# A change to a kernel

A Trainium2 kernel in Tile. Each change is traced through the code before it is run; then its result is given, and at the end why.

## The inputs

From the reference program:

~~~python
D_MODEL = 2048
BATCH = 1
SEQ = 256
DEPTH = 1
N_BRANCH = 4
BRANCH_WIDTH = 512
GLA_HEADS = 4
GLA_DK = 64
GLA_DV = 128
GLA_LOWRANK = 16
GLA_NORMALIZER = 16.0
GLA_CHUNK = 64
LRU_WIDTH = 512
LRU_BLOCKS = 4
LRU_BLOCK_DIM = LRU_WIDTH // LRU_BLOCKS
LRU_CONV = 4
LRU_C = 8.0
NSA_HEADS = 4
NSA_DH = 128
NSA_CMP_LEN = 32
NSA_CMP_STRIDE = 16
NSA_SEL_BLOCK = 64
NSA_SEL_TOPK = 16
NSA_WINDOW = 512
NSA_QBLOCK = 128
RWKV_HEADS = 8
RWKV_DH = 64
RWKV_WIDTH = RWKV_HEADS * RWKV_DH
RWKV_W_LORA = 96
RWKV_A_LORA = 96
RWKV_G_LORA = 256
RWKV_SPLITS = (RWKV_WIDTH, RWKV_WIDTH, RWKV_WIDTH, RWKV_W_LORA, RWKV_A_LORA, RWKV_G_LORA)
RWKV_IN = sum(RWKV_SPLITS)
NUM_BUCKETS = 32
MAX_DISTANCE = 128
D_FF = 5632
FFN_CONV = 3
IN_SPLITS = (
    GLA_HEADS * GLA_DK, GLA_HEADS * GLA_DK, GLA_HEADS * GLA_DV, GLA_HEADS * GLA_DV, GLA_LOWRANK,
    LRU_WIDTH, LRU_WIDTH,
    NSA_HEADS * NSA_DH, 6 * NSA_DH, 3 * NSA_HEADS,
    RWKV_IN,
    N_BRANCH * D_MODEL,
)
NEG_BIG = 1e9
~~~

The reference program's inputs, by name, type and shape:

~~~text
x: float32 [1, 256, 2048]
rel_bias: float32 [32, 4]
attn_norm: float32 [1, 2048]
ffn_norm: float32 [1, 2048]
w_in: float32 [1, 2048, 14044]
gla_w_gk: float32 [1, 16, 256]
gla_b_gk: float32 [1, 256]
gla_out_norm: float32 [1, 128]
lru_conv_w: float32 [1, 4, 512]
lru_conv_b: float32 [1, 512]
lru_w_a: float32 [1, 4, 128, 128]
lru_b_a: float32 [1, 512]
lru_w_i: float32 [1, 4, 128, 128]
lru_b_i: float32 [1, 512]
lru_lambda: float32 [1, 512]
nsa_cmp_pos: float32 [1, 32, 128]
nsa_cmp_k1: float32 [1, 4096, 128]
nsa_cmp_k2: float32 [1, 128, 128]
nsa_cmp_v1: float32 [1, 4096, 128]
nsa_cmp_v2: float32 [1, 128, 128]
nsa_q_norm: float32 [1, 128]
nsa_k_norm: float32 [1, 128]
rwkv_mu: float32 [1, 1984]
rwkv_w0: float32 [1, 512]
rwkv_w_lora: float32 [1, 96, 512]
rwkv_a0: float32 [1, 512]
rwkv_a_lora: float32 [1, 96, 512]
rwkv_g_lora: float32 [1, 256, 512]
rwkv_k_k: float32 [1, 512]
rwkv_k_a: float32 [1, 512]
rwkv_r_k: float32 [1, 8, 64]
rwkv_ln_w: float32 [1, 512]
rwkv_ln_b: float32 [1, 512]
w_branch: float32 [1, 4, 512, 2048]
w_out: float32 [1, 2048, 2048]
ffn_up: float32 [1, 2048, 11264]
ffn_conv_w: float32 [1, 3, 11264]
ffn_conv_b: float32 [1, 11264]
ffn_down: float32 [1, 5632, 2048]
~~~

## The kernel

This version passes the check below. Parts that the changes do not touch are left out, as marked.

~~~python
import math
from contextlib import contextmanager
import numpy as np
import concourse.bacc as bacc
import concourse.bass as bass
import concourse.tile as tile
from concourse import mybir
from concourse.bass_utils import run_bass_kernel_spmd
F32 = mybir.dt.float32
F32R = mybir.dt.float32r
U8 = mybir.dt.uint8
AF = mybir.ActivationFunctionType
ALU = mybir.AluOpType
MULT, ADD, SUB = ALU.mult, ALU.add, ALU.subtract
S = 256
D = 2048
P = 128
NB = 4
DFF = 5632
NEG = -1.0e30
C1 = -0.5 * math.exp(-0.5)
OFF = {}
# ... lines 23 to 31 left out
IN_TOTAL = _o
OFF["pad"] = (IN_TOTAL, 36)
FEAT_GROUPS = (
# ... lines 35 to 47 left out
WIDE = ("r", "gv", "nv")
FFN_PARTS = ((0, 8), (8, 15), (15, 22))
FEAT_W = {n: sum(OFF[m][1] for m in ms) for n, ms in FEAT_GROUPS}
PRM = {}
# ... lines 52 to 59 left out
NPRM = _o
CST = {}
# ... lines 62 to 68 left out
NCST = _o
def _t5_bucket(n):
    n = np.maximum(n, 0)
    nf = np.maximum(n, 1).astype(np.float32)
    large = 16 + (np.log(nf / np.float32(16)) / np.float32(math.log(128 / 16)) * np.float32(16)).astype(np.int32)
    large = np.minimum(large, 31)
    return np.where(n < 16, n, large)
def _constants():
    c = np.zeros((P, NCST), np.float32)
    def put(name, a, rows=slice(0, P)):
        o, w = CST[name]
        c[rows, o:o + w] = a
    p = np.arange(P)
    put("ident", np.eye(P))
# ... lines 83 to 118 left out
def _chunks(w):
    k, n = w.shape
    b = 1024 // n
    return np.ascontiguousarray(w.reshape(k // (b * P), b, P, n).transpose(0, 2, 1, 3)).reshape(k // (b * P), P, b * n)
def _halves(w):
    return _chunks(np.concatenate([w[:, o:o + 256] for o in range(0, w.shape[1], 256)], 0))
def _wide(w):
    return _chunks(np.concatenate([w[:, o:o + 512] for o in range(0, w.shape[1], 512)], 0))
# ... lines 127 to 144 left out
    def put(name, vec):
        o, w = PRM[name]
        prm[:, o:o + w] = np.reshape(vec, (w, P)).T
# ... lines 148 to 197 left out
class Kern:
    def __init__(self, tc, A, pools):
        self.tc, self.nc, self.A = tc, tc.nc, A
        self.pools = pools
        self.nt = 0
    @contextmanager
    def at(self, band):
        tc = self.tc
        old = tc.cur_priority
        tc.cur_priority = self.bands.get(band, BAND[band])
        yield
        self.bands[band] = tc.cur_priority
        tc.cur_priority = old
    def sb(self, tag, shape, dt=F32, name=None):
        self.nt += 1
        return self.pools["m"].tile(list(shape), dt, tag=tag, bufs=BUFS[tag], name=f"{name or tag}_{self.nt}")
    def m4(self, name, a=4):
        t = self.sb("m4", [P, 1024], F32, name)
        return t.rearrange("p (a b) -> p a b", a=a)
    def ft(self, name, a=4):
        t = self.sb("ft", [P, 1024], F32, name)
        return t.rearrange("p (a b) -> p a b", a=a)
    def m2(self, name, a=2):
        t = self.sb("m2", [P, 512], F32, name)
        return t.rearrange("p (a b) -> p a b", a=a)
    def m1(self, name, a=4):
        t = self.sb("m1", [P, 256], F32, name)
        return t.rearrange("p (a b) -> p a b", a=a)
    def ps(self, name="mp"):
        self.nt += 1
        return self.pools["mp"].tile([P, 512], F32, tag="mp", name=f"{name}_{self.nt}")
    def sm(self, shape, name="sm"):
        self.nt += 1
        return self.pools["sm"].tile(list(shape), F32, tag=f"sm{self.nt}", bufs=1, name=f"{name}_{self.nt}")
    def col(self, name, j=0, n=1):
        o = PRM[name][0]
        return self.prm[:, o + j:o + j + n]
    def cst(self, name, rows=slice(0, P)):
        if name in self.plain:
            return self.plain[name]
        o, w = CST[name]
        return self.cstt[rows, o:o + w]
    def act(self, out, in_, func, scale=1.0, bias=0.0, **kw):
        return self.nc.scalar.activation(out, in_, func, bias=bias, scale=scale, **kw)
    def stt(self, out, in0, scalar, in1, op0, op1):
        return self.nc.vector.scalar_tensor_tensor(out, in0, scalar, in1, op0=op0, op1=op1)
    def tt(self, out, a, b, op, eng=None):
        return (eng or self.nc.vector).tensor_tensor(out, a, b, op=op)
    def ts(self, out, a, s1, s2, op0, op1=None, eng=None):
        if op1 is None:
            return (eng or self.nc.vector).tensor_scalar(out, a, s1, None, op0=op0)
        return (eng or self.nc.vector).tensor_scalar(out, a, s1, s2, op0=op0, op1=op1)
    def mm(self, out, lhsT, rhs, start=True, stop=True, **kw):
        return self.nc.tensor.matmul(out, lhsT, rhs, start=start, stop=stop, **kw)
    def stream(self, arr, c0, width, nblk):
        nc = self.nc
        nb, ns = 1024 // width, 512 // width
        for d in range(0, nblk, nb):
# ... lines 256 to 259 left out
            raw = self.pools["w"].tile([P, 1024], F32, tag="raw", bufs=BUFS["raw"], name=f"raw_{self.nt}")
            src = arr[c0 + d // nb]
            if self.first:
                with self.at("load"):
                    nc.sync.dma_start(raw[:, 0:512], src[:, 0:512])
                    nc.sync.dma_start(self.prm, self.A["prm"])
                self.extras.pop(0)()
                with self.at("load"):
                    nc.sync.dma_start(raw[:, 512:1024], src[:, 512:1024])
                self.first = False
            else:
                with self.at("load"):
                    nc.sync.dma_start(raw, src)
            for b in range(2):
                with self.at("split"):
                    self.nt += 1
                    wh = self.pools["w"].tile([P, 512], F32R, tag="wh", bufs=BUFS["wh"], name=f"wh_{self.nt}")
                    wl = self.pools["w"].tile([P, 512], F32R, tag="wl", bufs=BUFS["wl"], name=f"wl_{self.nt}")
                    rb = raw[:, b * 512:(b + 1) * 512]
                    nc.scalar.copy(wh, rb)
                    nc.vector.tensor_tensor(wl, rb, wh.bitcast(F32), op=SUB)
                for o in range(0, 512, width):
                    yield wh[:, o:o + width], wl[:, o:o + width]
    def acc(self):
        self.nt += 1
        t = self.pools["acc"].tile([P, 1024], F32, tag="acc", bufs=2, name=f"acc_{self.nt}")
        return t.rearrange("p (q h t) -> p q h t", q=2, h=2)
    def group_A(self, blocks, nblk, xk, cols=((0, 128), (128, 128)), tiles=None, one=False):
        ps = None
        if tiles is None:
            ps = self.acc()
            tiles = [ps[:, q] for q in range(2)]
        with self.at("big"):
            for kk in range(nblk):
                wh, wl = next(blocks)
                x = xk(kk).rearrange("p h (a i) -> p h i a", a=2)
                for q, (o, w) in enumerate(cols):
                    out = tiles[q][0:w].rearrange("p h (i a) -> p h i a", a=2)
                    m = self.mm(out[:, 0] if one else out, wh[:, o:o + w], x[:, 0] if one else x, start=(kk == 0), stop=False,
                                skip_group_check=True)
                    if self.pin:
                        self.tc.keep_in_program_order(m)
                        self.pin = False
                    if one:
                        self.mm(out[:, 0], wh[:, o:o + w], x[:, 1], start=False, stop=False, skip_group_check=True)
                    self.mm(out[:, 0 if one else 1], wl[:, o:o + w], x[:, 0], start=False, stop=(kk == nblk - 1), skip_group_check=True)
        return [t.rearrange("p h (i a) -> p h a i", a=2) for t in tiles] if ps is None else ps.rearrange(
            "p q h (i a) -> p q h a i", a=2)
    def group_B(self, blocks, nblk, xk, width):
        v = self.acc().rearrange("p q h t -> p q (h t)")
        with self.at("big"):
            for kk in range(nblk):
                wh, wl = (t.rearrange("p (a i) -> p i a", a=2) for t in next(blocks))
                x = xk(kk)
                for tt in range(2):
                    ss = slice(tt * P, tt * P + P)
                    for pi, (a, b) in enumerate(((0, wh), (0, wl), (1, wh))):
                        m = self.mm(v[:, tt, 0:width].rearrange("p (i a) -> p i a", a=2), x[:, a, ss], b, start=(kk == 0 and pi == 0),
                                    stop=(kk == nblk - 1 and pi == 2), skip_group_check=True)
                        if self.pin:
                            self.tc.keep_in_program_order(m)
                            self.pin = False
        return v[:, :, 0:width].rearrange("p t (i a) -> p t a i", a=2)
    def by_half(self, t):
        return t.rearrange("p q (a i) -> p q a i", a=2)
    def fold(self, dst, ps, rows=P):
        dst = self.by_half(dst)
        self.nc.scalar.copy(dst, ps[0:rows, :, 0])
        self.tt(dst, dst, ps[0:rows, :, 1], ADD)
    def pair(self, tag, name):
        return self.sb(tag, [P, 2, 2, 256], F32R, name)
    def split(self, tag, src, name):
        hi, lo = (self.sb(tag, list(src.shape), F32R, name) for _ in range(2))
        self.nc.scalar.copy(hi, src)
        self.tt(lo, src, hi.bitcast(F32), SUB)
        return hi, lo
    def mm3(self, out, a, b, start=True, stop=True):
        for i, (x, y) in enumerate(((0, 0), (0, 1), (1, 0))):
            self.mm(out, a[x], b[y], start=(start and i == 0), stop=(stop and i == 2))
    def hilo(self, src, scale=1.0, names="x", tag="hh"):
        res = []
        for g in range(2):
            t, v = self.pair(tag, names), src[:, 2 * g:2 * g + 2, :]
            self.act(t[:, :, 0, :], v, AF.Copy, scale=scale)
            self.stt(t[:, :, 1, :], v, scale, t[:, :, 0, :].bitcast(F32), MULT, SUB)
            res.append(t)
        return res
    def norm_split(self, src, gname, k0, dst):
        for a in range(src.shape[1]):
            gn = self.col(gname, k0 + a)
            self.act(dst[:, a, 0, :], src[:, a, :], AF.Copy, scale=gn)
            self.stt(dst[:, a, 1, :], src[:, a, :], gn, dst[:, a, 0, :].bitcast(F32), MULT, SUB)
    def norm_sum(self, src, acc=None):
        nc = self.nc
        sq = self.sb("th", [P, 4, 256], F32, "sq")
        self.act(sq, src, AF.Square)
        g = nc.gpsimd
        self.tt(sq[:, 0:2, :], sq[:, 0:2, :], sq[:, 2:4, :], ADD, g)
        red = self.m1("red", 1)[:, 0, :]
        self.tt(red, sq[:, 0, :], sq[:, 1, :], ADD, g)
        if acc is not None:
            self.tt(red, red, acc, ADD, g)
        return red
    def norm_tok(self):
        nc = self.nc
        ss = self.sm([P, 2, 2], "sstok")
        for n, t in enumerate(self.xtok):
            self.tc.keep_in_program_order(self.act(t, t, AF.Square, accum_out=ss[:, n // 2, n % 2:n % 2 + 1]))
        self.rtok = self.sm([P, 2], "rstok")
        nc.vector.tensor_reduce(self.rtok, ss, axis=mybir.AxisListType.X, op=ADD)
        self.act(self.rtok, self.rtok, AF.Sqrt, scale=1.0 / D, bias=self.cst("eps6"))
        nc.vector.reciprocal(self.rtok, self.rtok)
        self.hrtok = self.sm([P, 2], "hrstok")
        self.ts(self.hrtok, self.rtok, 0.5, None, MULT)
        d = self.m1("rsd", 2)
        for tt in range(2):
            self.ts(d[:, tt, :], self.cst("ident"), self.rtok[:, tt:tt + 1], None, MULT)
        ps = self.ps("ss")
        with self.at("big"):
            self.mm(ps[:, 0:256], self.cst("ones"), d.rearrange("p a t -> p (a t)"))
        rs = self.pools["c"].tile([P, 256], F32, tag="rs", bufs=1, name=f"rs_{self.nt}")
        nc.scalar.copy(rs, ps[:, 0:256])
        self.rs = rs
        self.rs4 = rs.unsqueeze(1).broadcast_to([P, 4, 256])
    def norm_fin(self, red):
        nc = self.nc
        ps = self.ps("ss")
        with self.at("big"):
            self.mm(ps[:, 0:256], self.cst("ones"), red)
        rs = self.pools["c"].tile([P, 256], F32, tag="rs", bufs=1, name=f"rs_{self.nt}")
        rt = self.m1("rt", 1)
        self.act(rt[:, 0, :], ps[:, 0:256], AF.Sqrt, scale=1.0 / D, bias=self.cst("eps6"))
        nc.vector.reciprocal(rs, rt[:, 0, :])
        self.rs = rs
        self.rs4 = rs.unsqueeze(1).broadcast_to([P, 4, 256])
    def scaled(self, t, ps, rows=P):
        self.fold(t, ps, rows)
        self.tt(t, t, self.rs4[0:rows, 0:t.shape[1], :], MULT)
    def feat(self, name, hk):
        arr = self.A["wf_" + name]
        w = FEAT_W[name]
        if name in ("gv", "nv"):
            return self.group_B(self.stream(arr, 0, w, 16), 16, hk, w)
        if name in ("lg", "gqk", "gg", "nkv", "nq"):
            F = self.ft(name)
        else:
            with self.at("evac"):
                F = self.sb("th", [P, 4, 256], F32, "F")
        if name == "r":
            tiles = [self.ps("r").rearrange("p (h t) -> p h t", h=2) for _ in range(4)]
            tiles = self.group_A(self.stream(arr, 0, w, 16), 16, hk, cols=[(128 * q, 128) for q in range(4)], tiles=tiles)
            for q in range(4):
# ... lines 412 to 415 left out
        for h in range(2):
            if name == "misc" and h == 0:
                ps = self.group_A(blocks, 16, hk, cols=((0, 124), (124, 96)))
                with self.at("evac"):
                    for q, rows in ((0, 124), (1, 96)):
                        self.scaled(F[0:rows, q:q + 1, :], ps[:, q:q + 1], rows)
            else:
                ps = self.group_A(blocks, 16, hk)
# ... lines 424 to 427 left out
    def setup(self):
        nc, A = self.nc, self.A
        self.bands = {}
        self.extras = []
        self.first = True
        self.chunk = 0
        self.loras = []
        self.pin = False
        c = self.pools["c"]
        with self.at("load"):
# ... lines 438 to 442 left out
        with self.at("load"):
            self.prm = c.tile([P, NPRM], F32, name="prm")
        xg, hl = [], []
        def piece(i):
            g, h = i // 2, i % 2
            if h == 0:
                xg.append(self.sb("mg", [P, 4, 256], F32, "xin"))
            hl.append(self.pair("hh", "h"))
            sl = slice(2 * h, 2 * h + 2)
            with self.at("load"):
                for n in ((0, 1), (1, 2)) if i == 0 else ((0, 2),):
                    nc.sync.dma_start(xg[g][:, 2 * h + n[0]:2 * h + n[1], :], A["xT"][:, 2 * i + n[0]:2 * i + n[1], :])
            with self.at("split"):
                self.norm_split(xg[g][:, sl, :], "attn_g", 2 * i, hl[i])
        self.extras = [lambda i=i: piece(i) for i in range(8)]
        self.every = 1
        self.hl = hl
        ones, eps = c.tile([P, P], F32, name="ones"), c.tile([P, 1], F32, name="eps")
# ... lines 461 to 463 left out
        def consts():
            self.cstt = c.tile([P, NCST], F32, name="cstt")
            self.load_after(self.hl[7][0:1, 1, 1, 0:1], self.cstt, A["cst"])
        def tokens():
            self.xtok = []
            for n in range(4):
                t = self.sb("m4", [P, 1024], F32, "xtok")
                with self.at("load"):
                    self.tc.keep_in_program_order(nc.sync.dma_start(t, A["x"][n]))
                self.xtok.append(t)
        self.consts, self.tokens = consts, tokens
    def shift_evac(self, dst, ps, mu0, n, rows=P):
        for j in range(n):
            m, om = self.col("mu", mu0 + j), self.omu[:, mu0 + j:mu0 + j + 1]
            self.act(dst[0:rows, j, :], ps[0:rows, j, :], AF.Identity, scale=om[0:rows])
            self.stt(dst[0:rows, j, 1:], ps[0:rows, j, :255], m[0:rows], dst[0:rows, j, 1:], MULT, ADD)
    def rwkv_in(self, name, ps):
        if name == "r":
# ... lines 482 to 502 left out
    def load_after(self, dep, dst, src):
        d = dst[0:1]
        while len(d.shape) > 2:
            d = d[:, 0]
        with self.at("load"):
            self.nc.gpsimd.tensor_copy(d[:, 0:1], dep)
            self.nc.sync.dma_start(dst, src)
    def lora_load(self, name, dep):
        t = self.sb("mg", [P, 2, 512], F32, name)
        self.load_after(dep[0:1, 0, 0:1], t, self.A[name].rearrange("p (a n) -> p a n", a=2))
        self.loras.append(t)
    def masks_load(self, dep):
        c, nc = self.pools["c"], self.nc
        self.gm = c.tile([P, 6, 64], U8, name="gm")
        self.hst = c.tile([P, 4, P], F32R, name="hst")
        gmf = self.m2("gmf", 8)[:, 0:6, :]
        hs = self.m2("hstf", 4)
        self.load_after(dep[0:1, 0, 0:1], gmf, self.A["gmask"].rearrange("p (l t) -> p l t", l=6))
        self.load_after(dep[0:1, 0, 0:1], hs, self.A["hst"].rearrange("p (j t) -> p j t", j=4))
        with self.at("mix"):
            nc.gpsimd.tensor_copy(self.gm, gmf)
            nc.vector.tensor_copy(self.hst, hs)
    def rwkv_lora(self):
# ... lines 526 to 534 left out
        f2 = lambda t: t.rearrange("p a t -> p (a t)")
        lora = [t.rearrange("p (a n) -> p a n", a=2) for t in self.split("mg", f2(lora), "lora")]
        for src, idx, bias, dst in ((tw, 0, hw0, thw), (self.rw_xa, 1, ha0, tha)):
            src = self.split("m1", src[0:96, 0, :], "ls")
            for jp in range(2):
                ps = self.ps("lora")
                for q in range(2):
                    j = 2 * jp + q
                    self.mm3(ps[:, q * 256:q * 256 + 256], [t[0:96, idx, j * 128:(j + 1) * 128] for t in lora], src)
                    self.act(dst[:, j, :], ps[:, q * 256:q * 256 + 256], AF.Tanh, scale=0.5, bias=bias[:, j:j + 1])
        self.rw_tha = tha
# ... lines 546 to 552 left out
        self.act(self.eneg, b, AF.Exp, scale=-1.0)
        sg = self.m2("sg")
        self.act(sg, self.rw_xg, AF.Tanh, scale=0.5)
        self.ts(sg, sg, 0.5, 0.5, MULT, ADD)
        gl = [t.rearrange("p (a n) -> p a n", a=2) for t in self.split("mg", f2(gl), "gl")]
        sg = [t.rearrange("p (a n) -> p a n", a=2) for t in self.split("m2", f2(sg), "sg")]
        self.rw_g = self.m4("rw_g")
        for jp in range(2):
            ps = self.ps("gl")
            for q in range(2):
                j = 2 * jp + q
                for kk in range(2):
                    self.mm3(ps[:, q * 256:q * 256 + 256], [t[:, kk, j * 128:(j + 1) * 128] for t in gl], [t[:, kk, :] for t in sg],
                             start=(kk == 0), stop=(kk == 1))
            nc.scalar.copy(self.rw_g[:, 2 * jp:2 * jp + 2, :], ps.rearrange("p (q t) -> p q t", q=2))
    def head_norm(self, sq4, sel, pre, post):
        nc = self.nc
        ps = self.ps("hn")
        for j in range(4):
            self.mm(ps[32 * j:32 * j + 32, 0:256], sel, sq4[:, j, :], tile_position=(0, 32 * j))
        st = self.m1("st", 1)[:, 0, :]
        pre(st, ps[:, 0:256])
        for t in range(2):
            nc.vector.reciprocal(st[:, t * P:(t + 1) * P], st[:, t * P:(t + 1) * P])
        ih = self.sb("m1", [P, 256], F32R, "ih")
        il = self.sb("m1", [P, 256], F32R, "il")
        nc.scalar.copy(ih, st)
        self.tt(il, st, ih.bitcast(F32), SUB)
        for jp in range(2):
            pb = self.ps("hb")
# ... lines 583 to 595 left out
        def pre(out, ps):
            self.ts(out, ps, 1e-24, None, ALU.max)
            self.act(out, out, AF.Sqrt)
        def post(jp, pb):
            self.tt(kk[:, 2 * jp:2 * jp + 2, :], kk[:, 2 * jp:2 * jp + 2, :], pb, MULT)
# ... lines 601 to 618 left out
    def rwkv_ops(self, c):
# ... lines 620 to 622 left out
        T = {}
# ... lines 624 to 627 left out
        self.tt(bk[:, :, 1, :], v(self.rw_k2), v(self.eneg), MULT)
        nc.scalar.copy(bk[64:128, :, 2, :], bk[64:128, :, 0, :])
        self.stt(ar[:, :, 0, 1:], self.rw_kk[:, :, c * 64 + 1:c * 64 + 64], -1.0, self.ein[:, :, c * 64:c * 64 + 63], MULT, MULT)
        self.act(ar[:, :, 0, 0:1], self.rw_kk[:, :, c * 64:c * 64 + 1], AF.Copy, scale=-1.0)
# ... lines 632 to 634 left out
    def flat(self, t):
        return t.rearrange("p j s -> p (j s)")
    def rwkv_blocks(self, Ts):
        nc = self.nc
        H = (slice(0, 64), slice(64, 128))
        n = self.m4("N", 16)
        nd = self.pools["d"].tile([16, P, 64], F32, name="n_rows")
        zd = self.pools["d"].tile([2, 2, 16, 2, 32, 16], F32, name="z_rows")
# ... lines 643 to 651 left out
        nb = self.sb("mg", [P, 32, 32], F32, "N32")
        zb = self.m2("Z32", 32)
        tmp = self.m1("ztmp", 1)[:, 0, :]
        nc.sync.dma_start(self.flat(zb), self.A["z0"])
# ... lines 656 to 673 left out
    def rwkv_corners(self):
# ... lines 675 to 678 left out
        ps1 = self.ps("P").rearrange("p (u s) -> p u s", u=16)
        pp = self.m2("pp", 16)
        lo, hi = slice(0, 32), slice(32, 64)
        for u in range(16):
# ... lines 683 to 686 left out
        ps2 = self.ps("ZP").rearrange("p (u s) -> p u s", u=16)
        for o, eng in ((0, nc.scalar.copy), (64, nc.vector.tensor_copy)):
            r = slice(o, o + 32)
            eng(pp[r], ps1[r])
            for u in range(16):
                self.mm(ps2[r, u, :], y[r, u, lo], pp[r, u, :], tile_position=(o, o))
            eng(z[r, :, hi], ps2[r])
        self.rw_z = z
    def rwkv_pre(self, c, T):
# ... lines 696 to 698 left out
        H = (slice(0, 64), slice(64, 128))
# ... lines 700 to 712 left out
        T["z"], T["mt"] = self.rw_z[:, 4 * c:4 * c + 4, :], mt
        uv = self.sb("m2", [P, 4, 2, 64], F32, "uv")
        nc.gpsimd.memset(uv[0:64, :, 0, :], 0.0)
        nc.gpsimd.memset(uv[64:128, :, 1, :], 0.0)
# ... lines 717 to 724 left out
        if c < 3:
            ec = self.rw_ec[:, :, c:c + 1]
            ht = self.sb("m4", [P, 4, 3, 64], F32, "ht")
            self.tt(ht[:, :, 0:2, :].rearrange("p j a s -> p j (a s)"), bk[:, :, 0:2, :].rearrange("p j a s -> p j (a s)"),
                    ec.broadcast_to([P, 4, 128]), MULT)
            nc.scalar.copy(ht[64:128, :, 2, :], ht[64:128, :, 0, :])
            tk = self.sb("m2", [P, 2, 4, 64], F32, "tk")
            pt = [self.ps("TK")[:, 0:256].rearrange("p (j d) -> p j d", j=4) for _ in range(2)]
            for j in range(4):
# ... lines 734 to 738 left out
            for par in range(2):
                nc.scalar.copy(tk[:, par], pt[par])
            T["tk"] = tk
        return T
    def rwkv_chain(self, c, T, st):
        nc = self.nc
        H = (slice(0, 64), slice(64, 128))
# ... lines 746 to 749 left out
        for j, par, h in heads:
            self.mm(ps[h, j, :], mt[:, par, j, 0:64], uv[:, j, par, :], start=(j == 0), stop=(st is None), skip_group_check=True)
        if st is not None:
            for j, par, h in heads:
                self.mm(ps[h, j, :], ar[h, j, 0, :], st[h, j, :], start=False, stop=True, skip_group_check=True)
        g = self.m1("G")
        nc.scalar.copy(g, ps)
        ps = g4("U")
        for j in range(4):
            for h in H:
                self.mm(ps[h, j, :], z[h, j, :], g[h, j, :])
        nc.vector.tensor_copy(uv[0:64, :, 0, :], ps[0:64])
        nc.scalar.copy(uv[64:128, :, 1, :], ps[64:128])
        new = None
        if c < 3:
            tk = T["tk"]
            ps = g4("S")
            for j in range(4):
                for par in range(2):
                    self.mm(ps[H[par], j, :], tk[:, par, j, :], uv[:, j, par, :])
            new = self.sb("st", [P, 4, 64], F32, "st")
            if st is None:
                nc.vector.tensor_copy(new, ps)
            else:
                sd = self.m1("sd")
                ec = self.rw_ec[:, :, c:c + 1]
                self.tt(sd, st, ec.broadcast_to([P, 4, 64]), MULT)
                self.tt(new, sd, ps, ADD)
        ps = g4("Yo")
        for j, par, h in heads:
            self.mm(ps[h, j, :], uv[:, j, par, :], mt[:, par, j, 64:128], start=(j == 0), stop=(st is None), skip_group_check=True)
        if st is not None:
            for j, par, h in heads:
                self.mm(ps[h, j, :], st[h, j, :], ar[h, j, 1, :], start=False, stop=True, skip_group_check=True)
        nc.scalar.copy(self.rw_y[:, :, c * 64:c * 64 + 64], ps)
        return new
    def rwkv_post(self):
        nc = self.nc
        y = self.rw_y
        bd = self.sb("bdr", [P, P], F32R, "bd")
        nc.vector.tensor_copy(bd, self.cst("bd1"))
        def head_sums(name, pair):
            ps = self.ps(name)
            for q in range(2):
                for i in range(2):
                    self.mm(ps[:, q * 256:(q + 1) * 256], bd, pair[:, q, i, :], start=(i == 0), stop=(i == 1))
            return ps.rearrange("p (q t) -> p q t", q=2)
# ... lines 797 to 802 left out
        def pre(out, ps):
            self.act(out, ps, AF.Sqrt, scale=1.0 / 64, bias=self.cst("epsln"))
        def post(jp, pb):
            for q in range(2):
                j = 2 * jp + q
                self.stt(yc[:, j, :], yc[:, j, :], self.col("ln_w", j), pb[:, q, :], MULT, MULT)
# ... lines 809 to 819 left out
    def rwkv_head(self):
        self.rwkv_kk()
        self.rw_ec = self.sm([P, 4, 4], "ec")
        self.nc.vector.tensor_copy(self.rw_ec, self.ein[:, :, 63:256:64])
        self.rw_T = [self.rwkv_ops(c) for c in range(4)]
        self.rwkv_blocks(self.rw_T)
    def rwkv(self):
        Ts = self.rw_T
        self.rw_y = self.m4("rw_y")
        self.rwkv_pre(0, Ts[0])
        st = None
        for c in range(4):
            if c < 3:
                self.rwkv_pre(c + 1, Ts[c + 1])
            st = self.rwkv_chain(c, Ts[c], st)
        return self.rwkv_post()
    def gelu2(self, out, x, tmp):
        self.act(tmp, x, AF.Square)
        self.ts(tmp, tmp, 0.044715, 1.0, MULT, ADD)
        self.tt(tmp, tmp, x, MULT)
        self.act(tmp, tmp, AF.Tanh, scale=math.sqrt(2.0 / math.pi))
        self.stt(out, tmp, 1.0, x, ADD, MULT)
    def lru_in(self, name, ps):
        if name == "lx":
            xc = self.ft("xc")
            for j in range(4):
                self.act(xc[:, j, :], ps[:, j, :], AF.Identity, scale=self.col("conv_w", 12 + j), bias=self.col("conv_b", j))
                for k in (2, 1, 0):
                    d = 3 - k
                    self.stt(xc[:, j, d:], ps[:, j, :S - d], self.col("conv_w", 4 * k + j), xc[:, j, d:], MULT, ADD)
            self.lr_xc = xc
        else:
            self.lr_g = ps
# ... lines 853 to 908 left out
    def gla_in(self, name, ps):
        nc = self.nc
        if name == "gqk":
            self.ts(ps[:, 0:2, :], ps[:, 0:2, :], 0.125, None, MULT)
            self.gl_qk = ps
        elif name == "gv":
            v = self.ft("glv", 2)
            for tt in range(2):
                self.act(self.by_half(v)[:, tt], ps[:, tt], AF.Copy, scale=self.rtok[:, tt:tt + 1])
            self.gl_v = v
        else:
            self.gl_g = ps
    def gla_decay(self):
# ... lines 922 to 925 left out
        for j in range(2):
            m = self.mm(ps[:, j * 256:(j + 1) * 256], sw[96:112, 0, j * 128:(j + 1) * 128], self.pk[96:112, :],
                        tile_position=(96, 0))
            if j == 0:
                self.tc.keep_in_program_order(m)
        z, l = self.m2("gz"), self.m2("gl")
        for j in range(2):
            self.act(z[:, j, :], ps[:, j * 256:(j + 1) * 256], AF.Identity, bias=self.col("b_gk", j))
# ... lines 934 to 936 left out
        self.stt(l, z, 0.0, l, ALU.min, SUB)
        b = self.m2("gb")
        for j in range(2):
            nc.vector.tensor_tensor_scan(b[:, j, :], self.cst("ones")[:, 0:1].broadcast_to([P, 256]), l[:, j, :], 0.0, op0=MULT, op1=ADD)
        self.gl_b = b
    def pinned(self, fn):
        mm = self.mm
        def one(*a, **kw):
            return self.tc.keep_in_program_order(mm(*a, **kw))
        self.mm = one
        res = fn()
        self.mm = mm
        self.pin = True
        return res
    def gla(self):
        nc = self.nc
        H = (slice(0, 64), slice(64, 128))
# ... lines 954 to 956 left out
        self.stt(self.gl_g, t, 1.0, self.gl_g, ADD, MULT)
        st = [self.m1("gst", 4) for _ in range(2)]
        idb = self.cst("eye64").unsqueeze(1).broadcast_to([P, 4, 64])
        def scores(Q, K):
            out = [self.ps("gs")[:, 0:256].rearrange("p (a t) -> p a t", a=4) for _ in range(2)]
            for j in range(2):
                for tl in range(2):
                    for odd in range(2):
                        for par in range(2):
                            o = odd ^ par
                            sl = slice(tl * 128 + 64 * o, tl * 128 + 64 * o + 64)
                            self.mm(out[par][H[o], 2 * j + tl, :], K[H[par], j, sl], Q[H[par], j, sl])
            return out
        def operands(lv):
            m = 1 << lv
            bv = b.rearrange("p j (n m) -> p (j n) m", m=2 * m)
            e = self.m2("ge")
            ev = e.rearrange("p j (n m) -> p (j n) m", m=2 * m)
            self.tt(ev, bv, bv[:, :, m - 1:m].broadcast_to([P, 256 // m, 2 * m]), SUB)
            self.act(e, e, AF.Abs)
            self.act(e, e, AF.Exp, scale=-1.0 / 16)
            qe = self.m4("qe")
            self.tt(qe.rearrange("p (a j) t -> p a j t", a=2), qk.rearrange("p (a j) t -> p a j t", a=2),
                    e.unsqueeze(1).broadcast_to([P, 2, 2, 256]), MULT)
            return qe
        qes = [operands(0)]
        ps = self.pinned(lambda: scores(qk[:, 0:2, :], qk[:, 2:4, :]))
        for par in range(2):
            self.tt(st[par], ps[par], idb, MULT)
        qes.append(operands(1))
        blk, st = st, [self.m2("gst", 4) for _ in range(2)]
        for par in range(2):
            nc.gpsimd.memset(st[par][64:128, :, 0:64], 0.0)
        sx = self.m2("gsx", 4)
        for _ in range(2):
            yield
        for lv in range(8):
# ... lines 994 to 997 left out
            if lv == 6:
                py = [self.ps("gy")[0:64, 0:256].rearrange("p (a t) -> p a t", a=4) for _ in range(2)]
                def cross():
                    for j in range(2):
                        for tl in range(2):
                            s0 = tl * 128
                            for par in range(2):
                                h = H[par]
                                self.mm(py[par][:, 2 * j + tl, :], qe[h, 2 + j, s0:s0 + 64], qe[h, j, s0 + 64:s0 + 128])
                self.pinned(cross)
                for par in range(2):
                    nc.vector.tensor_copy(st[par][0:64, :, 64:128], py[par])
            elif lv < 6:
                ps = self.pinned(lambda: scores(qe[:, 0:2, :], qe[:, 2:4, :]))
                mask = self.gm[:, lv:lv + 1, :].broadcast_to([P, 4, 64])
                for par in range(2):
                    nc.vector.copy_predicated(blk[par], mask, ps[par])
                    if lv == 5:
                        for o, h in enumerate(H):
                            nc.scalar.copy(st[par][h, :, 64 * o:64 * o + 64], blk[par][h])
            else:
                px = [self.ps("gx")[:, 0:256].rearrange("p (j t) -> p j t", j=2) for _ in range(2)]
                def far():
                    for j in range(2):
                        for par in range(2):
                            h = H[par]
                            self.mm(px[par][:, j, :], qe[h, 2 + j, 0:128], qe[h, j, 128:256])
                self.pinned(far)
                for par in range(2):
                    nc.scalar.copy(sx[:, 2 * par:2 * par + 2, :], px[par])
        yield
        o = self.m4("go")
        v = self.gl_v
        for j in range(2):
            ps = self.ps("go")
            for par in range(2):
                hh = 2 * j + par
                vs = slice(hh * 128, hh * 128 + 128)
                pq = ps[:, par * 256:(par + 1) * 256]
                self.mm(pq[:, 0:128], v[:, 0, vs], st[par][:, 2 * j, :])
                self.mm(pq[:, 128:256], v[:, 0, vs], sx[:, 2 * par + j, :], start=True, stop=False)
                self.mm(pq[:, 128:256], v[:, 1, vs], st[par][:, 2 * j + 1, :], start=False, stop=True)
            nc.scalar.copy(o[:, 2 * j:2 * j + 2, :], ps.rearrange("p (q t) -> p q t", q=2))
        sq = self.m4("gosq")
        self.act(sq, o, AF.Square)
        hg = self.sm([P, 1], "hg")
        self.ts(hg, self.col("gla_g"), 0.5, None, MULT)
        def pre(out, ps):
            self.act(out, ps, AF.Sqrt, scale=1.0 / 128, bias=self.cst("eps6"))
        def post(jp, pb):
            sl = slice(2 * jp, 2 * jp + 2)
            self.tt(o[:, sl, :], o[:, sl, :], pb, MULT)
# ... lines 1050 to 1053 left out
    def nsa_bias(self):
        nc = self.nc
        oh = self.sb("m4", [P, 1024], F32, "oh")
        nc.gpsimd.dma_start(oh[0:33, 0:388], self.A["oh"])
        ohr = self.sb("m2", [P, 512], F32R, "ohr")
        nc.scalar.copy(ohr[0:33, 0:384], oh[0:33, 0:384])
        tab = self.split("bdr", oh[0:33, 384:388], "rel")
        dr = self.pools["d"].tile([128, 4, 384], F32, name="bias_rows")
        for hp in range(2):
            row = self.m4("row", 1)[:, 0, 0:768].rearrange("p (h s) -> p h s", h=2)
            for q in range(2):
                h = 2 * hp + q
                ps = self.ps("rb")
                for i, t in enumerate(tab):
                    self.mm(ps[:, 0:384], t[:, h:h + 1].broadcast_to([33, P]), ohr[0:33, 0:384], start=(i == 0), stop=(i == 1))
                (nc.scalar.copy if q else nc.vector.tensor_copy)(row[:, q, :], ps[:, 0:384])
            nc.gpsimd.dma_start(dr[:, 2 * hp:2 * hp + 2, :], row)
        tz = self.m4("tz")
# ... lines 1072 to 1079 left out
    def nsa_gates(self):
        g = self.sm([P, 2, 12], "gate")
        ps = self.ps("gt")
        for tt in range(2):
            self.nc.tensor.transpose(ps[:, tt * 124:tt * 124 + 124], self.pk[0:124, tt * 128:(tt + 1) * 128], self.cst("ident")[0:124, 0:124])
        for tt in range(2):
            self.act(g[:, tt, :], ps[:, tt * 124 + 112:tt * 124 + 124], AF.Tanh, scale=0.5)
        self.ts(g, g, 0.5, 0.5, MULT, ADD)
        self.ns_g = g
    def nsa_in(self, name, ps):
        nc = self.nc
        if name == "nkv":
            self.ns_kv = ps
        elif name == "nv":
            v = self.sb("xg", [P, 512], F32, "nv").rearrange("p (a t) -> p a t", a=2)
            for tt in range(2):
                self.act(self.by_half(v)[:, tt], ps[:, tt], AF.Copy, scale=self.rtok[:, tt:tt + 1])
            self.ns_v = v
        else:
            self.ns_q = ps
# ... lines 1100 to 1105 left out
        for tt in range(2):
# ... lines 1107 to 1115 left out
    def nsa_blocks(self):
# ... lines 1117 to 1120 left out
        def part(w, qr, X):
            with self.at("load"):
                self.nt += 1
                rv = self.pools["w"].tile([P, 8, 128], F32, tag="raw", bufs=BUFS["raw"], name=f"raw_{self.nt}")
                nc.sync.dma_start(rv, self.A["cmp1"][4 * w + qr].rearrange("p (l j) -> p l j", l=8))
            with self.at("mix"):
                for l in range(8):
                    a = l % 4
                    self.mm(ps[32 * a:32 * a + 15, 128 * w:128 * w + 128], X[:, 8 * qr + l, :], rv[:, l, :],
                            start=(qr == 0 and l < 4), stop=(qr == 3 and l >= 4), tile_position=(0, 32 * a))
            self.pin = True
        for w in range(2):
            X = self.m2("cx", 1)[:, 0, 0:480].rearrange("p (l n) -> p l n", l=32)
            base = kv[:, w, :]
            for half in range(2):
                src = base[:, 16 * half:16 * half + 240].rearrange("p (n l) -> p l n", l=16)
                self.tt(X[:, 16 * half:16 * half + 16, :], src,
                        self.col("cpos", 16 * half, 16).unsqueeze(2).broadcast_to([P, 16, 15]), ADD)
            if w == 0:
                self.extras += [lambda: None] * 2
                self.every = 1
            for qr in range(4):
                self.extras.append(lambda w=w, qr=qr, X=X: part(w, qr, X))
    def nsa_compress(self):
        nc = self.nc
        kv = self.ns_kv
        res = []
        for w in range(2):
            hid, tmp = self.sm([P, 15], "hid"), self.sm([P, 15], "hidt")
            part = self.sb("bdr", [P, P], F32, "c1p")
            nc.gpsimd.memset(part, 0.0)
            for a in range(4):
                r = slice(32 * a, 32 * a + 15)
                (nc.scalar.copy if a % 2 else nc.vector.tensor_copy)(part[r], self.ns_c1[r, 128 * w:128 * w + 128])
            ph = self.ps("c1s")
            self.mm(ph[:, 0:15], part, self.cst("sel4"))
            nc.scalar.copy(hid, ph[:, 0:15])
            self.gelu2(hid, hid, tmp)
            self.ts(hid, hid, 0.5, None, MULT)
            res.append(hid)
        sw = self.m1("cw2", 2)
        nc.gpsimd.dma_start(sw, self.A["sw2"][:, 0:256].rearrange("p (a n) -> p a n", a=2))
        ps = self.ps("c2")
        self.mm(ps[:, 0:15], sw[:, 0, :], res[0])
        kc = self.sm([P, 15], "kc")
        nc.vector.tensor_copy(kc, ps[:, 0:15])
        self.mm(ps[0:15, 128:256], res[1], sw[:, 1, :])
        vc = self.sm([P, 128], "vc")
        nc.scalar.copy(vc[0:15, :], ps[0:15, 128:256])
        self.ns_vc = vc
        sq = self.m2("ksq")
        self.act(sq, kv[:, 2:4, :], AF.Square)
        p1 = self.ps("kss")
        self.mm(p1, self.cst("ones"), sq.rearrange("p a t -> p (a t)"))
        sc = self.sm([P, 15], "kcsq")
        self.act(sc, kc, AF.Square)
        p2 = self.ps("kcs")
        self.mm(p2[:, 0:15], self.cst("ones"), sc)
        rk = self.m2("krt")
        self.act(rk.rearrange("p a t -> p (a t)"), p1, AF.Sqrt, scale=1.0 / 128, bias=self.cst("eps6"))
        rc = self.sm([P, 15], "kcr")
        self.act(rc, p2[:, 0:15], AF.Sqrt, scale=1.0 / 128, bias=self.cst("eps6"))
        nc.vector.reciprocal(rc, rc)
        for a in range(2):
            for t in range(2):
                r = rk[:, a, t * P:(t + 1) * P]
                nc.vector.reciprocal(r, r)
        kn = self.m4("kn")[:, 0:2, :]
        self.stt(kn, kv[:, 2:4, :], self.col("kg"), rk, MULT, MULT)
        self.stt(kc, kc, self.col("kg"), rc, MULT, MULT)
        self.ns_kn, self.ns_kc = kn, kc
    def nsa(self):
        nc = self.nc
        q, rq, kn, kc, vc, v, tz = self.ns_q, self.ns_rq, self.ns_kn, self.ns_kc, self.ns_vc, self.ns_v, self.ns_tz
        AX = mybir.AxisListType.X
        y = self.m4("nsy")
        idn = self.cst("ident")
        vs, ks = self.split("ops", v, "v"), self.split("ops", kn, "kn")
        ps = self.ps("nc").rearrange("p (a n) -> p a n", n=64)
        lc = self.sm([P, 8, 15], "lc")
        for tt in range(2):
            for h in range(4):
                i = 4 * tt + h
                self.mm(ps[:, i, 0:15], q[:, h, tt * 128:(tt + 1) * 128], kc)
                self.stt(lc[:, i, :], ps[:, i, 0:15], rq[:, i:i + 1], self.ns_bc[:, tt, h, :], MULT, ADD)
        mx, sm3 = self.sm([P, 8], "mx"), self.sm([P, 8, 3], "sums")
        nc.vector.tensor_reduce(mx, lc, axis=AX, op=ALU.max)
        self.tt(lc, lc, mx.unsqueeze(2).broadcast_to([P, 8, 15]), SUB)
        self.act(lc, lc, AF.Exp)
        mc = self.cst("mc").rearrange("p (t n) -> p t n", t=2).unsqueeze(2).broadcast_to([P, 2, 4, 15])
        self.tt(lc.rearrange("p (t h) n -> p t h n", t=2), lc.rearrange("p (t h) n -> p t h n", t=2), mc, MULT)
        nc.vector.tensor_reduce(sm3[:, :, 0], lc, axis=AX, op=ADD)
        self.ts(sm3[:, :, 0], sm3[:, :, 0], 1e-30, None, ALU.max)
        nm = self.sm([P, 8, 2], "nm")
        w = self.sm([P, 8, 3], "wts")
        for tt in range(2):
            L = 128 * (tt + 1)
            bo = 0 if tt else 128
            pts = []
            for h in range(4):
                i = 4 * tt + h
                ps = self.ps("sc")[:, 0:2 * L].rearrange("p (a s) -> p a s", a=2)
                qs = self.split("bdr", q[:, h, tt * 128:(tt + 1) * 128], "q")
                self.mm3(ps, qs, [t[:, :, 0:L] for t in ks])
                pt = self.m4("pt", 1)[:, 0, 0:2 * L].rearrange("p (a s) -> p a s", a=2)
                self.stt(pt, ps, rq[:, i:i + 1], tz[:, h:h + 1, bo:bo + L].broadcast_to([P, 2, L]), MULT, ADD)
                nc.vector.tensor_reduce(nm[:, i, :], pt, axis=AX, op=ALU.max)
                self.ts(nm[:, i, :], nm[:, i, :], -1.0, None, MULT)
                for a in range(2):
                    self.act(pt[:, a, :], pt[:, a, :], AF.Exp, bias=nm[:, i, a:a + 1], accum_out=sm3[:, i, 1 + a:2 + a])
                pts.append(pt)
            ws = w[:, 4 * tt:4 * tt + 4, :]
            nc.vector.reciprocal(ws, sm3[:, 4 * tt:4 * tt + 4, :])
            self.tt(ws, ws, self.ns_g[:, tt, :].rearrange("p (g h) -> p h g", g=3), MULT)
            lt = lc[:, 4 * tt:4 * tt + 4, :]
            self.tt(lt, lt, ws[:, :, 0:1].broadcast_to([P, 4, 15]), MULT)
            for h in range(4):
                for a in range(2):
                    self.act(pts[h][:, a, :], pts[h][:, a, :], AF.Copy, scale=ws[:, h, 1 + a:2 + a])
            srcs = [(None, 0)] + [(a, s) for a in range(2) for s in range(tt + 1)]
            po = self.ps("no")
            for n, (a, st) in enumerate(srcs):
                pp = self.ps("ptp").rearrange("p (h t) -> p h t", h=4)
                rows = 15 if a is None else 128
                for h in range(4):
                    src = lt[:, h, :] if a is None else pts[h][:, a, st * 128:(st + 1) * 128]
                    nc.tensor.transpose(pp[0:rows, h, :], src, idn)
                if a is None:
                    pT = self.m2("pT", 4)
                    nc.scalar.copy(pT[0:rows], pp[0:rows])
                    self.mm(po, vc[0:15, :], pT[0:rows].rearrange("p h t -> p (h t)"), start=(n == 0), stop=False)
                else:
                    cs = slice(a * 128, (a + 1) * 128)
                    self.mm3(po, [t[:, st, cs] for t in vs], self.split("m2", pp.rearrange("p h t -> p (h t)"), "pT"),
                             start=False, stop=(n == len(srcs) - 1))
            nc.vector.tensor_copy(y[:, :, tt * 128:(tt + 1) * 128], po.rearrange("p (h t) -> p h t", h=4))
        return y
    def gates(self, th, blocks, hk):
        v = self.group_B(blocks, 16, hk, 512)
        with self.at("evac"):
            for tt in range(2):
                self.act(self.by_half(th)[:, tt], v[:, tt], AF.Tanh, scale=self.hrtok[:, tt:tt + 1])
    def branch(self, n, cg, yk, th, first):
        v = self.group_B(self.stream(self.A["w_branch"], 8 * n + 2 * cg, 512, 4), 4, yk, 512)
        with self.at("evac"):
            if first:
                self.merged[cg] = self.sb("mg", [P, 2, 512], F32, f"merged{cg}")
            m, t = self.merged[cg], self.by_half(th)
            for tt in range(2):
                self.stt(self.by_half(m if first else th)[:, tt], t[:, tt], 1.0, v[:, tt], ADD, MULT)
                if not first:
                    self.tt(m[:, tt], m[:, tt], th[:, tt], ADD)
    def turned(self, src):
        res = []
        for g in range(2):
            ps = self.ps("tr").rearrange("p (a t) -> p a t", a=2)
            for a in range(2):
                for tt in range(2):
                    o = (2 * g + a) * P
                    self.nc.tensor.transpose(ps[:, a, tt * P:(tt + 1) * P], src[:, tt, o:o + P], self.cst("ident"))
            t = self.pair("hh", "mg")
            self.act(t[:, :, 0, :], ps, AF.Copy, scale=0.5)
            self.stt(t[:, :, 1, :], ps, 0.5, t[:, :, 0, :].bitcast(F32), MULT, SUB)
            res.append(t)
        return res
    def tick(self, most=0):
        if len(self.pending) > most:
            self.pending.pop(0)()
    def pairs(self, hl):
        return lambda kk: hl[kk // 2][:, kk % 2]
    def full(self, out):
        nc = self.nc
        self.setup()
        hk = self.pairs(self.hl)
        def feats(names, fn):
            for n in names:
                ps = self.feat(n, hk)
                if n == "r":
                    def norm(ps=ps, fn=fn):
                        with self.at("evac"):
                            self.norm_tok()
                            fn("r", ps)
                        self.lora_load("lora", self.rw_r)
                    self.extras = [self.consts, self.tokens, lambda: None, norm]
                    continue
                self.every = 2
                with self.at("evac"):
                    fn(n, ps)
                if n == "k":
                    self.lora_load("g_lora", self.rw_k)
                    self.masks_load(self.rw_k)
        self.merged, self.pending = [None] * 4, []
        def merge(n, y, first=False, then=None):
            yk = self.pairs(y)
            blocks = self.stream(self.A["w_gate"], n * 32, 512, 64)
            for cg in range(4):
                with self.at("evac"):
                    th = self.sb("th", [P, 2, 512], F32, "th")
                self.gates(th, blocks, hk)
                self.pending.append(lambda cg=cg, th=th: self.branch(n, cg, yk, th, first))
                self.tick(1)
                if then and cg == 2:
                    with self.at("mix"):
                        then()
        feats(("r", "k", "misc"), self.rwkv_in)
        with self.at("mix"):
            self.rwkv_lora()
            self.rwkv_head()
        feats(("lx", "lg"), self.lru_in)
        with self.at("mix"):
            y = self.hilo(self.lru(), names="yb", tag="yh")
        feats(("v",), self.rwkv_in)
        merge(1, y, True, self.rwkv_corners)
        with self.at("mix"):
            y = self.hilo(self.rwkv(), names="yd", tag="yh")
# ... lines 1336 to 1339 left out
        def step():
            with self.at("mix"):
                next(steps, None)
        self.extras = [step] * 14
        self.every = 3
        merge(3, y)
        self.pin = False
        for _ in steps:
            pass
# ... lines 1349 to 1354 left out
        while self.extras:
            self.extras.pop(0)()
        self.pin = False
        with self.at("mix"):
            self.nsa_bias()
# ... lines 1360 to 1378 left out
                xr = self.sb("mg", [P, 4, 256], F32, "xres")
# ... lines 1380 to 1412 left out
    def glu(self, g, up, h2):
# ... lines 1414 to 1419 left out
        with self.at("evac"):
            u = self.sb("th", [P, 4, 256], F32, "u")
            for q in range(4):
# ... lines 1423 to 1426 left out
                self.stt(u[:, q, 2:], ps[:, q, :254], w(0), u[:, q, 2:], MULT, ADD)
            th = self.m2("uth")
            self.act(th, u[:, 0:2, :], AF.Tanh, scale=0.5)
            self.stt(th, th, 1.0, u[:, 0:2, :], ADD, MULT)
# ... lines 1431 to 1435 left out
BAND = {"load": 0, "split": 1_000_000, "evac": 2_000_000, "mix": 3_000_000, "big": 4_000_000}
BUFS = {"raw": 5, "wh": 6, "wl": 6, "hh": 8, "m4": 8, "fd": 1, "ft": 3, "mg": 4, "yh": 2, "ops": 4, "m2": 4, "m1": 4, "st": 2, "bdr": 3,
        "pk": 1, "xa": 1, "xg": 1, "th": 2}
def open_pools(tc, stack):
    e = stack.enter_context
    return {
        "c": e(tc.tile_pool(name="c", bufs=1)),
        "sm": e(tc.tile_pool(name="sm", bufs=1)),
        "w": e(tc.tile_pool(name="w", bufs=1)),
        "m": e(tc.tile_pool(name="m", bufs=1)),
        "mp": e(tc.tile_pool(name="mp", bufs=4, space=bass.MemoryType.PSUM)),
        "acc": e(tc.tile_pool(name="acc", bufs=2, space=bass.MemoryType.PSUM)),
        "d": e(tc.tile_pool(name="d", bufs=1, space=bass.MemoryType.DRAM)),
    }
def kernel(**inputs):
    from contextlib import ExitStack
    arrays = _layout({k: np.asarray(v) for k, v in inputs.items()})
    nc = bacc.Bacc("TRN2", target_bir_lowering=False, num_devices=1)
    A = {n: nc.dram_tensor("in_" + n, a.shape, mybir.dt.from_np(a.dtype), kind="ExternalInput").ap() for n, a in arrays.items()}
    out = nc.dram_tensor("out", (P, 16, S), F32, kind="ExternalOutput").ap()
    with tile.TileContext(nc, schedule_with_timeline_sim=True) as tc, ExitStack() as stack:
        Kern(tc, A, open_pools(tc, stack)).full(out)
    r = run_bass_kernel_spmd(nc, [{"in_" + n: a for n, a in arrays.items()}], core_ids=[0])
    o = np.asarray(r.results[0]["out"])
    return np.ascontiguousarray(o.transpose(2, 1, 0).reshape(1, S, D))
~~~

## The check

Each version is built for the chip and then run in the instruction-level simulator with its race detector on. The run must end, and the outputs must be finite and agree with the reference within bounds. A version can fail by a data race, a semaphore race, a deadlock, NaN or inf, wrong values, a read of memory that it has not written, or a refusal by the build. The simulator fills memory that was never written with NaN and refuses most reads of bytes that still belong to an earlier tile. Tile gives a tile its slot at its first write; tiles of one tag take their slots in the order in which the code first writes them, while other ready work may be reordered; a deadlock over slots is found when the kernel is built.

## Change 1, to the kernel above

~~~diff
--- before.py
+++ after.py
@@ -333,7 +333,9 @@
         self.nc.scalar.copy(hi, src)
         self.tt(lo, src, hi.bitcast(F32), SUB)
         return hi, lo
-    def mm3(self, out, a, b, start=True, stop=True):
+    def mm3(self, out, a, b, start=True, stop=True, turns=False):
+        if turns:
+            out, b = out.rearrange("p (i a) -> p i a", a=2), [t.rearrange("p (a i) -> p i a", a=2) for t in b]
         for i, (x, y) in enumerate(((0, 0), (0, 1), (1, 0))):
             self.mm(out, a[x], b[y], start=(start and i == 0), stop=(stop and i == 2))
     def hilo(self, src, scale=1.0, names="x", tag="hh"):
@@ -1196,6 +1198,7 @@
         y = self.m4("nsy")
         idn = self.cst("ident")
         vs, ks = self.split("ops", v, "v"), self.split("ops", kn, "kn")
+        vcs = self.split("bdr", vc[0:15, :], "vc")
         ps = self.ps("nc").rearrange("p (a n) -> p a n", n=64)
         lc = self.sm([P, 8, 15], "lc")
         for tt in range(2):
@@ -1246,14 +1249,13 @@
                     src = lt[:, h, :] if a is None else pts[h][:, a, st * 128:(st + 1) * 128]
                     nc.tensor.transpose(pp[0:rows, h, :], src, idn)
                 if a is None:
-                    pT = self.m2("pT", 4)
-                    nc.scalar.copy(pT[0:rows], pp[0:rows])
-                    self.mm(po, vc[0:15, :], pT[0:rows].rearrange("p h t -> p (h t)"), start=(n == 0), stop=False)
+                    self.mm3(po, vcs, self.split("m2", pp[0:rows].rearrange("p h t -> p (h t)"), "pT"), stop=False, turns=True)
                 else:
                     cs = slice(a * 128, (a + 1) * 128)
                     self.mm3(po, [t[:, st, cs] for t in vs], self.split("m2", pp.rearrange("p h t -> p (h t)"), "pT"),
-                             start=False, stop=(n == len(srcs) - 1))
-            nc.vector.tensor_copy(y[:, :, tt * 128:(tt + 1) * 128], po.rearrange("p (h t) -> p h t", h=4))
+                             start=False, stop=(n == len(srcs) - 1), turns=True)
+            nc.vector.tensor_copy(y[:, :, tt * 128:(tt + 1) * 128].rearrange("p (a h) t -> p a h t", a=2),
+                                  po.rearrange("p (h t a) -> p a h t", h=2, a=2))
         return y
     def gates(self, th, blocks, hk):
         v = self.group_B(blocks, 16, hk, 512)
~~~

### Trace

1. The hunks in order.
 - `mm3` gains `turns`. It re-views `out` as `p (i a) -> p i a` and each `b` as `p (a i) -> p i a`; other callers get `turns=False`.
 - `nsa` gains `vcs = self.split("bdr", vc[0:15, :], "vc")`: two new F32R tiles [15,128] under pool tag `bdr`, written before the `tt` loop.
 - The `a is None` arm drops the `pT` tile and its ScalarE copy. It now splits `pp[0:rows]` into two `m2` tiles and issues three matmuls into `po`.
 - The other arm passes `turns=True` into the same PSUM bank `po`.
 - The evacuation of `po` into `y` reads a permuted view.

2. Does the permuted column order come back right? In `mm3`, b is [rows,512] with column a*256+i, and out column 2i+a receives it. The source column is 128*head+t. With head = 2a+h', a*256+i = 256a+128h'+t, so i = 128h'+t and the out column is 256h'+2t+a. The evacuation reads `po.rearrange("p (h t a) -> p a h t", h=2, a=2)`, which has t=128, hence column h'*256+2t+a. The destination `(a h)` places it at head 2a+h'. First element: head 0, t 0 goes to column 0. Middle: head 2, t 5 has a=1, h'=0, column 11; the read gives the same. Last: head 3, t 127 gives 256+254+1 = 511. All agree, and both arms use the same order, so the sums align.

3. Are the accumulation flags sound? The old first matmul had `start=(n == 0)`; the new first call uses the default `start=True` with `i == 0`, and `stop=False`. The later calls have `start=False`, and the final one has `stop` only for the last source. There is one group in `po`, whose bank holds 512 fp32, and its first matmul writes all 512 columns. The Trainium skill's PSUM page says that the first matmul of a group clears the written-bits and the rest accumulate; this chain does so.

4. Are the operands legal and the shapes matched? `split` takes `list(src.shape)`: [15,128] for `vc[0:15, :]`, [15,512] for `pp[0:15]` flattened. The stationary operand is [15,128] F32R and the moving one [15,256,2] F32R, both starting at partition 0, K=15. Output is [128,256,2], 512 columns in one bank. In `split`, `self.tt(lo, src, hi.bitcast(F32), SUB)` has a single PSUM input, `pp`, and a SBUF one. `group_B` uses the same view pair, with a moving inner step of 256 there. Nothing illegal shows in the printed lines.

5. Who writes the bytes of `vc`? `nc.scalar.copy(vc[0:15, :], ps[0:15, 128:256])` in `nsa_compress` writes exactly the 15 rows read, and `self.ns_vc = vc` carries the name. Rows 15 and up are never read. `pp[0:rows]` is written by the four transposes for rows 0 to 14. No unwritten byte is reached here.

6. Does tag `m2` hold up? `BUFS` gives 4. The `None` arm now takes two `m2` tiles instead of one; they are freed after their `mm3`. The next source takes two more, and the matmuls of the first depend on nothing later in `m2`. Two plus two fit, provided the `vcs` tiles exist. `ksq` and `krt` of `nsa_compress` are finished by `self.stt(kn, ...)`. No cycle inside `m2`.

7. Does tag `bdr` hold up? `BUFS` says `"bdr": 3`, and `sb` passes `bufs=BUFS[tag]`. The earlier users (`bd`, `rel`, `c1p`) have last readers before or apart from this code: `c1p` is read by `self.mm(ph[:, 0:15], part, self.cst("sel4"))`, upstream of `vc`. They can all leave. Slots are then taken in code order:
 - `vcs[0]`, first written by the ScalarE copy: slot 1.
 - `vcs[1]`, first written by the VectorE subtract: slot 2.
 - tt=0, h=0: `qs = self.split("bdr", q[:, h, ...], "q")`. Its `hi` takes slot 3.
 - Its `lo` needs a fourth live slot.

8. Which of the three can be released before that `lo` is written? `hi` of q is read by the subtract that writes `lo` itself, and by `self.mm3(ps, qs, ...)`, whose pair (1, 0) needs `lo`. So slot 3 is held until after `lo`. The `vcs` tiles are read by `self.mm3(po, vcs, ...)` in both trips of the `tt` loop, the last at tt=1, n=0, so their release follows that matmul.

9. Does that matmul depend on `lo`? Its moving operand comes from `pp`, transposed from `lt`. At tt=0, `lt` is multiplied by `ws[:, :, 0:1]`, and `nc.vector.reciprocal(ws, sm3[:, 4 * tt:4 * tt + 4, :])` reads sums written by `accum_out=sm3[:, i, 1 + a:2 + a]` for the four heads. Those come from `pt`, from `ps`, from `mm3(ps, qs, ...)` for h=0, which reads `lo`. The chain closes: `lo` waits for a slot of `vcs`; `vcs` waits for a matmul that waits on `lo`. At tt=1 the same dependence holds for heads 4 to 7.

10. Could reordering open it? Tiles of a tag are first written in code order, so the `q` tiles cannot take slots ahead of `vcs`. Both `vcs` tiles stay live up to tt=1, so only one slot serves every `q` pair, whatever order the other ready work takes. Left-out code of `nsa_q` or `nsa_bias` could only hold more `bdr` slots, not add any. Before the change, the pair took two of three slots and was freed after its `mm3`.

11. Weighing. The permutation, flags, operand shapes and written bytes all come out right. The slot cycle on `bdr` is certain on every schedule: two long-lived tiles plus a live pair need four slots and three exist. It should be met when the kernel is built, before any value is computed. The forecast is a deadlock over slots.

Verdict before the run: it deadlocks (chance of passing: 3 in 100).

### Result

The version deadlocked.

~~~text
DeadlockException: Deadlock detected!
Tile xres_1229_8167 (needed by I-8168, InstDMACopy from kernel.py::1382) is waiting for a slot of tag 'mg' of pool 'm' (bufs=4); all of that tag's slots are held by merged0_336_2362, merged1_370_2590, merged2_408_2891, merged3_503_3490.
Tile q_890_6031 (needed by I-6033, InstTensorTensor from kernel.py::245) is waiting for a slot of tag 'bdr' of pool 'm' (bufs=3); all of that tag's slots are held by q_889_6030, vc_880_5997, vc_881_5998.
Tile wh_1145_7620 (needed by I-7622, InstTensorCopy from kernel.py::279) is waiting for a slot of tag 'wh' of pool 'w' (bufs=6); all of that tag's slots are held by wh_1134_7548, wh_1135_7558, wh_1137_7570, wh_1138_7580, wh_1142_7598, wh_1143_7608.
Tile raw_1159_7728 (needed by I-7729, InstDMACopy from kernel.py::272) is waiting for a slot of tag 'raw' of pool 'w' (bufs=5); all of that tag's slots are held by raw_1144_7618, raw_1147_7640, raw_1150_7662, raw_1153_7684, raw_1156_7706.
If the tiles on a line above must be live at the same time, raise bufs= for their tag or give some of them another tag.
  line 1458, in kernel: with tile.TileContext(nc, schedule_with_timeline_sim=True) as tc, ExitStack() as stack:
~~~

## Trying a fix

Steps 7 to 10 found it: `q_890_6031`, the low half of the first `q` split, waits for one of three `bdr` slots held by `q_889_6030`, `vc_880_5997` and `vc_881_5998`. The long-lived pair needs slots outside `bdr`; the two of `st` are idle after `rwkv_chain`.

~~~diff
--- before.py
+++ after.py
@@ -1199,5 +1199,5 @@
         idn = self.cst("ident")
         vs, ks = self.split("ops", v, "v"), self.split("ops", kn, "kn")
-        vcs = self.split("bdr", vc[0:15, :], "vc")
+        vcs = self.split("st", vc[0:15, :], "vc")
         ps = self.ps("nc").rearrange("p (a n) -> p a n", n=64)
         lc = self.sm([P, 8, 15], "lc")
~~~

With `vcs` in the two `st` slots, each `q` pair again has three `bdr` slots. The `vc` rows take 512 bytes against 1024 for a state tile, so no space is added, and the last state is read at chunk 3, before `nsa`. What remains is a use of `st` in left-out lines, or a fault in the turned matmuls hidden by the deadlock; both seem unlikely. Chance of passing: 90 in 100.

The patched version passed the check.

The run confirms that the build completes and the outputs agree once `vcs` leaves `bdr`; the patched version was not run on a chip. The patch cures the fault for the check and gives up no part of the change. That `st` is idle rests on the printed lines, where `rwkv_chain` is its one user. Raising `"bdr": 3` to 4 is another place to mend, untested, at one more slot of space.

## Why change 1 failed

Tiles that must be live together need that many slots of their tag, and tiles of one tag take them in the order in which the code first writes them. The first half of the rule comes from the message, the second from the stated order of first writes. Before the change, the matmul read `vc` directly from its `sm` tile, which has a tag of its own, so `bdr` served the `q` pairs alone in the loop.

On a chip. The build stops while the instructions are being ordered, so no program exists and nothing reaches a chip.

The trace in hindsight. Steps 7 to 10 decided it, and the message bears them out.

One step is false in its words. Step 9 says "heads 4 to 7": there are four heads, 0 to 3, and at `tt` = 1 it is the index `i = 4 * tt + h` that runs 4 to 7. The dependence itself holds.

Step 10 mentions left-out code of `nsa_q`, a name that the printed lines do not show, and of `nsa_bias`, which is left out only in part, but its conclusion does not rest on them. The patched version's pass supports steps 2 to 5 in the simulator, since it keeps the permuted columns and the accumulation group.

To carry over. When a change gives long-lived tiles an existing tag, add their slots to the most other tiles of that tag that must be live at the same time. If the sum exceeds `bufs`, check whether the last readers of the tiles that hold the slots depend on the tile that would wait.
